# A change to a kernel

A Trainium2 kernel in Tile. Each change is traced through the code before it is run; then its result is given, and at the end why.

## The inputs

From the reference program:

~~~python
D_MODEL = 1024
BATCH = 1
SEQ = 1024
DEPTH = 2
DEC_BATCH = 1
DEC_SEQ = 512
PAST_LEN = 128
HEAD_DIM = 64
CONV_WIDTH = D_MODEL // 2
CONV_K = 3
SWA_HEADS = D_MODEL // 128
SWA_KV_HEADS = SWA_HEADS // 4
WINDOW = 128
AX_HEADS = D_MODEL // 128
AX_KV_HEADS = AX_HEADS // 4
DIFF_HEADS = D_MODEL // 256
MEM_HEADS = 4
N_MEM = 256
GRID_W = 64
Q_BLOCK = 128
ROPE_THETA = 10000.0
EPS = 1e-6
NEG = -1e30
SWA_Q = SWA_HEADS * HEAD_DIM
SWA_KV = SWA_KV_HEADS * HEAD_DIM
AX_Q = AX_HEADS * HEAD_DIM
AX_KV = AX_KV_HEADS * HEAD_DIM
DIFF_QK = 2 * DIFF_HEADS * HEAD_DIM
DIFF_V = DIFF_HEADS * 2 * HEAD_DIM
MEM_WIDTH = MEM_HEADS * HEAD_DIM
MIX_WIDTH = CONV_WIDTH + SWA_Q + MEM_WIDTH
EVEN_SPLITS = (CONV_WIDTH, CONV_WIDTH, CONV_WIDTH, SWA_Q, SWA_KV, SWA_KV, MEM_WIDTH, MIX_WIDTH)
ODD_SPLITS = (AX_Q, AX_KV, AX_KV, DIFF_QK, DIFF_QK, DIFF_V, MEM_WIDTH, MIX_WIDTH)
IN_WIDTH = sum(EVEN_SPLITS)
N_EVEN = (DEPTH + 1) // 2
N_ODD = DEPTH // 2
_drawn_inputs = setup_inputs
def setup_inputs(seed: int = 0) -> dict:
    key = jax.random.key(seed)
    ks = jax.random.split(key, 18)
    f32 = jnp.float32
    nrm = lambda k, shp, sc: jax.random.normal(k, shp, f32) * sc
    gain = lambda k, shp: 1.0 + 0.02 * jax.random.normal(k, shp, f32)
    return {
        'x_prompt': nrm(ks[0], (BATCH, SEQ, D_MODEL), 1.0),
        'x_sample': nrm(ks[1], (DEC_BATCH, DEC_SEQ, D_MODEL), 1.0),
        'mem_prompt': nrm(ks[2], (BATCH, N_MEM, D_MODEL), 1.0),
        'mem_sample': nrm(ks[3], (DEC_BATCH, N_MEM, D_MODEL), 1.0),
        'norm_g': gain(ks[4], (DEPTH, D_MODEL)),
        'w_in': nrm(ks[5], (DEPTH, D_MODEL, IN_WIDTH), D_MODEL ** -0.5),
        'w_out': nrm(ks[6], (DEPTH, MIX_WIDTH, D_MODEL), MIX_WIDTH ** -0.5),
        'mem_norm_g': gain(ks[7], (DEPTH, D_MODEL)),
        'w_mem_kv': nrm(ks[8], (DEPTH, D_MODEL, 2 * MEM_WIDTH), D_MODEL ** -0.5),
        'mem_qk_g': gain(ks[9], (DEPTH, 2, HEAD_DIM)),
        'conv_w': nrm(ks[10], (N_EVEN, CONV_K, CONV_WIDTH), CONV_K ** -0.5),
        'swa_qk_g': gain(ks[11], (N_EVEN, 2, HEAD_DIM)),
        'swa_sink': nrm(ks[12], (N_EVEN, SWA_HEADS), 0.5),
        'ax_qk_g': gain(ks[13], (N_ODD, 2, HEAD_DIM)),
        'diff_qk_g': gain(ks[14], (N_ODD, 2, HEAD_DIM)),
        'diff_lambda': nrm(ks[15], (N_ODD, 4, HEAD_DIM), 0.1),
        'diff_subln_g': gain(ks[16], (N_ODD, 2 * HEAD_DIM)),
    }
def setup_inputs(seed=0):
    import zlib
    import numpy as np
    out = dict(_drawn_inputs(seed))
    spreads = {}
    factors = {'norm_g': 3.167,
     'mem_norm_g': 8.0,
     'mem_qk_g': 8.0,
     'swa_qk_g': 8.0,
     'swa_sink': 8.0,
     'ax_qk_g': 8.0,
     'diff_qk_g': 8.0,
     'diff_subln_g': 8.0}
    for name, (base, spread) in spreads.items():
        noise = np.random.default_rng([zlib.crc32(name.encode()), seed]).standard_normal(out[name].shape)
        drawn = base * np.exp(spread * noise) if base else spread * noise
        out[name] = __import__('jax').numpy.asarray(drawn.astype(out[name].dtype))
    for name, factor in factors.items():
        out[name] = (out[name] * factor).astype(out[name].dtype)
    return out
~~~

## The kernel

This version passes the check below. Parts that the changes do not touch are left out, as marked.

~~~python
import math
from contextlib import ExitStack
import concourse.bass as bass
import concourse.tile as tile
from concourse import mybir
from concourse._compat import with_exitstack
from concourse.masks import make_identity
F32 = mybir.dt.float32
BF16 = mybir.dt.bfloat16
F32R = mybir.dt.float32r
ACTF = mybir.ActivationFunctionType
ALU = mybir.AluOpType
AXL = mybir.AxisListType
PSUM = bass.MemoryType.PSUM
DRAM = bass.MemoryType.DRAM
D = 1024
KT = D // 128
HD = 64
WINDOW = 128
GRID_W = 64
EPS = 1e-6
NEG = -1e30
TMAX = 1024
GROUPS = {"p": 1024, "s": 512}
# ... lines 25 to 33 left out
CHUNKS = [L0_CHUNKS, L1_CHUNKS]
BUF_TABLE = {
# ... lines 36 to 39 left out
TABS = ["swa_q", "swa_k", "ax_q", "ax_k", "diff_q", "diff_k"]
def in_order(tc, chains):
# ... lines 42 to 48 left out
    for tiles in chains.values():
        prev = None
        for _, ins in sorted((first[t.tensor.name] for t in tiles), key=lambda x: x[0]):
            if prev is not None and prev is not ins:
                tc.add_manual_dep(
# ... lines 54 to 59 left out
def trunk_kernel(ctx: ExitStack, tc: tile.TileContext, a: dict, dbg=None):
    nc = tc.nc
    const = ctx.enter_context(tc.tile_pool(name="const", bufs=1))
    sb = ctx.enter_context(tc.tile_pool(name="sb", bufs=1))
    dr = ctx.enter_context(tc.tile_pool(name="dr", bufs=1, space=DRAM))
    psum = ctx.enter_context(tc.tile_pool(name="psum", bufs=1, space=PSUM))
    BUFS = dict(BUF_TABLE)
    chains = {}
    def ring(pool, shape, dt, tag, nm, stream=""):
        t = pool.tile(shape, dt, tag=tag, name=nm, bufs=BUFS[tag])
        chains.setdefault((tag, stream), []).append(t)
        return t
    def bw(nm):
        return ring(sb, [128, 512], F32, "bw", nm)
    def aw(nm):
        return ring(sb, [128, 512], F32, "aw", nm)
    def et(nm):
        return ring(sb, [128, 1024], F32, "e", nm)
    def small(n, nm):
        return sb.tile([128, n], F32, tag="sm", name=nm, bufs=BUFS["sm"])
    def smalla(n, nm):
        return ring(sb, [128, n], F32, nm, nm)
    def tabt(n, nm):
        return ring(sb, [128, 256], F32, "tb", nm)[:, 0:n]
    def f32(ap):
        return ap.bitcast(F32)
    def dma(out, in_):
        nc.sync.dma_start(
            out=f32(out) if out.dtype == F32R else out, in_=f32(in_) if in_.dtype == F32R else in_
        )
    ident_r = const.tile([128, 128], F32R, name="ident_r")
    ident = f32(ident_r)
    ident0 = ring(sb, [128, 256], F32, "tb", "ident0")[:, 0:128]
    make_identity(nc, ident0)
    nc.vector.tensor_copy(out=ident_r, in_=ident0)
    mhalf = const.tile([128, 16], F32, name="mhalf")
    nc.vector.memset(mhalf, -0.5)
    ones = const.tile([128, 2], F32, name="ones")
    nc.vector.memset(ones, 1.0)
    wmask = const.tile([128, 2, 128], F32, name="wmask")
    nsink = const.tile([128, 8], F32, name="nsink")
    convw = const.tile([128, 4, 3], F32, name="convw")
    mg = const.tile([128, 2, 2, HD], F32, name="mg")
    gsub = const.tile([128, 1], F32, name="gsub")
    lamb = const.tile([128, 1], F32, name="lamb")
    lam_init = 0.8 - 0.6 * math.exp(-0.3 * 1)
    CW = const.tile([128, 4, 3], F32, name="convw_half")
    def load_constants():
        nc.sync.dma_start(out=wmask, in_=a["wmask"].rearrange("s p j -> p s j"))
        nc.sync.dma_start(out=nsink, in_=a["swa_sink"][0].partition_broadcast(128))
        nc.vector.tensor_scalar(out=nsink, in0=nsink, scalar1=-1.0, scalar2=None, op0=ALU.mult)
        nc.sync.dma_start(out=convw, in_=a["conv_w"])
        nc.sync.dma_start(out=mg, in_=a["mem_qk_g"].partition_broadcast(128))
        nc.sync.dma_start(out=gsub, in_=a["diff_subln_g"].rearrange("o p -> p o"))
        nc.vector.tensor_scalar(out=gsub, in0=gsub, scalar1=0.5 * (1.0 - lam_init), scalar2=None, op0=ALU.mult)
        lv = tabt(4 * HD, "lv").rearrange("p (k d) -> p k d", k=4)
        nc.sync.dma_start(out=lv, in_=a["diff_lambda"][0].partition_broadcast(128))
        lpr = tabt(2 * HD, "lpr").rearrange("p (a d) -> p a d", a=2)
        nc.vector.tensor_tensor(out=lpr, in0=lv[:, 0:4:2, :], in1=lv[:, 1:4:2, :], op=ALU.mult)
        ls = small(2, "ls")
        nc.vector.tensor_reduce(out=ls, in_=lpr, axis=AXL.X, op=ALU.add)
        nc.scalar.activation(out=ls, in_=ls, func=ACTF.Exp)
        nc.vector.tensor_tensor(out=lamb, in0=ls[:, 0:1], in1=ls[:, 1:2], op=ALU.subtract)
        nc.vector.tensor_scalar(out=lamb, in0=lamb, scalar1=lam_init, scalar2=None, op0=ALU.add)
        nc.vector.tensor_scalar(out=CW, in0=convw, scalar1=0.5, scalar2=None, op0=ALU.mult)
    tab = {}
    def rope_table(nm, tag="xh"):
        i = TABS.index(nm)
        g2 = tabt(2 * HD, "g2").rearrange("p (a d) -> p a d", a=2)
        nc.sync.dma_start(out=g2, in_=a["rope_g"][i].partition_broadcast(128))
        cs = ring(sb, [128, 1024], F32, tag, "cs").rearrange("p (t a d) -> p t a d", t=8, a=2)
        nc.sync.dma_start(out=cs, in_=a["rope"][1 if nm.startswith("ax") else 0])
        nc.gpsimd.tensor_tensor(
            out=cs, in0=cs, in1=g2.unsqueeze(1).to_broadcast([128, 8, 2, HD]), op=ALU.mult
        )
        tab[nm] = dr.tile([128, 8, 2, HD], F32, name=f"tab_{nm}")
        nc.sync.dma_start(out=tab[nm], in_=cs)
    S = {}
    for g, T in GROUPS.items():
        for l in range(2):
            hq = {0: [("q", 0), ("q", 1), ("mq", 0)], 1: [("q", 0), ("q", 1), ("dq", 0), ("dq", 1), ("dk", 0), ("dk", 1), ("mq", 0)]}[l]
            for k in hq:
                S[g, l, *k] = dr.tile([128, 4, T], F32R, name=f"st_{g}{l}{k[0]}{k[1]}")
            S[g, l, "k", 0] = dr.tile([128, 2, T], F32R, name=f"st_{g}{l}k")
            S[g, l, "v", 0] = dr.tile([128, 2, T // 128, 128], F32R, name=f"v_{g}{l}")
            S[g, l, "mk", 0] = dr.tile([128, 4, 256], F32R, name=f"mk_{g}{l}")
            S[g, l, "mv", 0] = dr.tile([128, 4, 2, 128], F32R, name=f"mv_{g}{l}")
            if l:
                for i in range(2):
                    S[g, l, "dv", i] = dr.tile([128, 2, T // 128, 256], F32R, name=f"dv_{g}{l}{i}")
            S[g, l, "zg"] = dr.tile([128, 10, T], F32, name=f"zg_{g}{l}")
            S[g, l, "y"] = dr.tile([128, 10, T], F32, name=f"y_{g}{l}")
        S[g, "x1"] = dr.tile([T, D], F32, name=f"x1_{g}")
        for l in range(2):
            S[g, l, "h"] = dr.tile([128, KT, T], F32, name=f"h_{g}{l}")
    S["m", 1, "h"] = dr.tile([128, KT, 512], F32, name="h_m1")
    def split(out_hi, out_lo, src, lo_eng):
        nc.scalar.copy(out=out_hi, in_=src)
        lo_eng.tensor_tensor(out=out_lo, in0=src, in1=f32(out_hi), op=ALU.subtract)
    def urgent(f):
        def g(*args, **kw):
            with tc.high_priority():
                return f(*args, **kw)
        return g
    def first(f):
        return f
        def g(*args, **kw):
            with tc.high_priority():
                return f(*args, **kw)
        return g
    @first
    def load_w(src, pairs):
        hi, lo = [], []
        for kp in pairs:
            lo_ = ring(sb, [128, 2, 256], F32R, "wlo", "wlo")
            h = ring(sb, [128, 2, 256], F32R, "whi", "whi")
            raw = ring(sb, [128, 2, 256], F32, "wraw", "wraw")
            dma(out=raw, in_=src[kp].rearrange("p (k n) -> p k n", k=2))
            split(h, lo_, raw, nc.vector if kp % 2 == 0 else nc.gpsimd)
            hi.append(h)
            lo.append(lo_)
        return hi, lo
    def rstd(out, ss, mul, add):
        n = ss.free_size()
        nc.vector.tensor_scalar(out=ss, in0=ss, scalar1=mul, scalar2=add, op0=ALU.mult, op1=ALU.add)
        e = mhalf[:, 0:n]
        if len(ss.shape) == 3:
            e = e.rearrange("p (a b) -> p a b", a=ss.shape[1])
        nc.gpsimd.tensor_tensor(out=out, in0=ss, in1=e, op=ALU.pow)
    BG = []
    def bg(n=1):
        for _ in range(n):
            if BG:
                with tc.high_priority():
                    BG.pop(0)()
    def norm_steps(rows, put, banks="x"):
        hh = {}
        def vec(t):
            x = ring(sb, [128, 1024], F32, "xh", "x")
            dma(out=x, in_=rows[t])
            sq = bw("sqx").bitcast(BF16)
            ss = small(1, "ss")
            nc.scalar.activation(out=sq, in_=x, func=ACTF.Square, accum_out=ss)
            rs = small(1, "rs")
            rstd(rs, ss, 1.0 / D, EPS)
            nc.vector.tensor_scalar(out=x, in0=x, scalar1=rs, scalar2=None, op0=ALU.mult)
            hh[t] = x
        def tr(t, q):
            ps = ring(psum, [128, 4, 128], F32, banks, "hT")
            for k in range(4):
                kk = 4 * q + k
                nc.tensor.transpose(ps[:, k, :], hh[t][:, kk * 128:(kk + 1) * 128], ident)
            put(t, q, ps)
        v = [lambda t=t: vec(t) for t in range(4)]
        x = [lambda t=t, q=q: tr(t, q) for t in range(4) for q in range(2)]
        return [v[0], v[1], v[2], x[0], x[1], v[3], x[2], x[3], x[4], x[5], x[6], x[7]]
    def new_h():
        return [[None, None] for _ in range(4)]
    def times_gain(out, ps, gain, q):
        nc.vector.tensor_tensor(
            out=out, in0=ps, in1=gain[:, 4 * q:4 * q + 4].unsqueeze(2).to_broadcast([128, 4, 128]), op=ALU.mult
        )
    def put_act(hs, gain):
        def put(t, q, ps):
            hg = bw("hg").rearrange("p (k t) -> p k t", k=4)
            times_gain(hg, ps, gain, q)
            for i in range(2):
                if t == 0:
                    hs[2 * q + i][:] = [ring(sb, [128, 2, 512], F32R, "act", f"h{j}") for j in range(2)]
                hi, lo = hs[2 * q + i]
                sl = slice(t * 128, (t + 1) * 128)
                src = hg[:, 2 * i:2 * i + 2, :]
                nc.scalar.copy(out=hi[:, :, sl], in_=src)
                nc.vector.tensor_tensor(out=lo[:, :, sl], in0=src, in1=f32(hi[:, :, sl]), op=ALU.subtract)
        return put
    def put_dram(dst, tok0, gain):
        def put(t, q, ps):
            ht = ring(sb, [128, 512], F32, "stk", "ht").rearrange("p (k t) -> p k t", k=4)
            times_gain(ht, ps, gain, q)
            dma(out=dst[:, 4 * q:4 * q + 4, tok0 + t * 128:tok0 + (t + 1) * 128], in_=ht)
        return put
    def load_act(src, pairs):
        out = []
        for kp in pairs:
            lo = ring(sb, [128, 2, 512], F32R, "act", "alo")
            hi = ring(sb, [128, 2, 512], F32R, "act", "ahi")
            dma(out=lo, in_=src[:, 2 * kp:2 * kp + 2, :])
            for i in range(2):
                split(hi[:, i, :], lo[:, i, :], f32(lo[:, i, :]), nc.vector)
            out.append((hi, lo))
        return out
    def mm_a(out, hs, sl, w, mid=None):
        whi, wlo = w
        n = 2 * len(hs)
        for k in range(n):
            hi, lo = hs[k // 2]
            h, l_ = hi[:, k % 2, sl], lo[:, k % 2, sl]
            wh, wl = whi[k // 2][:, k % 2, :], wlo[k // 2][:, k % 2, :]
            nc.tensor.matmul(out=out, lhsT=h, rhs=wh, start=(k == 0), stop=False)
            nc.tensor.matmul(out=out, lhsT=h, rhs=wl, start=False, stop=False)
            nc.tensor.matmul(out=out, lhsT=l_, rhs=wh, start=False, stop=(k == n - 1))
            if mid and k == n // 4:
                mid()
    def mm_b(out, hs, w, csl, mid=None):
        whi, wlo = w
        n = 2 * len(hs)
        for k in range(n):
            hi, lo = hs[k // 2]
            h, l_ = hi[:, k % 2, :], lo[:, k % 2, :]
            wh, wl = whi[k // 2][:, k % 2, csl], wlo[k // 2][:, k % 2, csl]
            nc.tensor.matmul(out=out, lhsT=wh, rhs=h, start=(k == 0), stop=False)
            nc.tensor.matmul(out=out, lhsT=wh, rhs=l_, start=False, stop=False)
            nc.tensor.matmul(out=out, lhsT=wl, rhs=h, start=False, stop=(k == n - 1))
            if mid and k == n // 4:
                mid()
    TAIL = []
    RATE = [1]
    STACK = []
    def stack_now():
        while STACK:
            STACK.pop(0)()
    def flush(n=0):
        if n == 0:
            with tc.high_priority():
                stack_now()
        while len(TAIL) > n:
            with tc.high_priority():
                TAIL.pop(0)()
    def between(keep=2):
        if len(TAIL) > keep:
            flush(len(TAIL) - 1)
        else:
            bg(RATE[0])
    def store_stack(t, nh, dst, h0, tok):
        for hp in range(nh // 2):
            st = ring(sb, [128, 2, 2, 128], F32R, "stk", "stk")
            src = t[:, :, 2 * hp:2 * hp + 2, :]
            nc.scalar.copy(out=st[:, :, :, 0:HD], in_=src)
            nc.gpsimd.tensor_tensor(out=st[:, :, :, HD:128], in0=src, in1=f32(st[:, :, :, 0:HD]), op=ALU.subtract)
            def tail(st=st, hp=hp):
                ps = ring(psum, [128, 2, 2, 128], F32R, "x", "stT")
                for h in range(2):
                    for tt in range(2):
                        nc.tensor.transpose(ps[:, h, tt, :], st[:, tt, h, :], ident_r)
                ev = bw("stev").bitcast(F32R).rearrange("p (h t) -> p h t", h=2)
                nc.scalar.copy(out=ev, in_=f32(ps).rearrange("p h t d -> p h (t d)"))
                dma(out=dst[:, h0 + 2 * hp:h0 + 2 * hp + 2, tok:tok + 256], in_=ev)
            TAIL.append(tail)
    @first
    def prep(ps, nh, dst, h0, tok, table=None, gain=None, query=False):
        raw = bw("raw")[:, 0:2 * nh * HD].rearrange("p (t h d) -> p t h d", t=2, h=nh)
        nc.scalar.copy(out=raw, in_=ps)
        sq = bw("sq")[:, 0:2 * nh * HD].rearrange("p (t h d) -> p t h d", t=2, h=nh)
        nc.scalar.activation(out=sq, in_=raw, func=ACTF.Square)
        stack_now()
        ss = small(2 * nh, "ss").rearrange("p (t h) -> p t h", t=2)
        nc.vector.tensor_reduce(out=ss, in_=sq, axis=AXL.X, op=ALU.add)
        rs = small(2 * nh, "rs").rearrange("p (t h) -> p t h", t=2)
        if query:
            rstd(rs, ss, 1.0, HD * EPS)
        else:
            rstd(rs, ss, 1.0 / HD, EPS)
        nc.vector.tensor_tensor(
            out=raw, in0=raw, in1=rs.unsqueeze(3).to_broadcast([128, 2, nh, HD]), op=ALU.mult
        )
        if gain is not None:
            nc.gpsimd.tensor_tensor(
                out=raw, in0=raw,
                in1=gain.unsqueeze(1).unsqueeze(1).to_broadcast([128, 2, nh, HD]), op=ALU.mult,
            )
            STACK.append(lambda: store_stack(raw, nh, dst, h0, tok))
            return
        t0 = tok // 128
        tb = tabt(4 * HD, "tb").rearrange("p (t a d) -> p t a d", t=2, a=2)
        dma(out=tb, in_=tab[table][:, t0:t0 + 2])
        t2 = sq
        for i in range(2):
            o, n = slice(32 * i, 32 * i + 32), slice(32 - 32 * i, 64 - 32 * i)
            nc.gpsimd.tensor_tensor(
                out=t2[:, :, :, o], in0=raw[:, :, :, n],
                in1=tb[:, :, 1, o].unsqueeze(2).to_broadcast([128, 2, nh, 32]), op=ALU.mult,
            )
        nc.gpsimd.tensor_tensor(
            out=raw, in0=raw, in1=tb[:, :, 0, :].unsqueeze(2).to_broadcast([128, 2, nh, HD]), op=ALU.mult
        )
        nc.vector.tensor_tensor(out=raw, in0=raw, in1=t2, op=ALU.add)
        STACK.append(lambda: store_stack(raw, nh, dst, h0, tok))
    @first
    def put_v(ps, nh, d, dst, t0):
        n = min(nh, 128 // d)
        for h in range(0, nh, n):
            vt = ring(sb, [128, 512], F32R, "stk", "vt")[:, 0:4 * n * d].rearrange("p (h t e) -> p h t e", h=n, t=2)
            hi = vt[:, :, :, 0:d]
            src = ps[:, :, h:h + n, :].rearrange("p t h d -> p h t d")
            nc.scalar.copy(out=hi, in_=src)
            nc.vector.tensor_tensor(out=vt[:, :, :, d:2 * d], in0=src, in1=f32(hi), op=ALU.subtract)
            dma(out=dst[:, h:h + n, t0:t0 + 2, :], in_=vt)
    @first
    def silu2(ps, nm):
        th = bw(nm)
        nc.scalar.activation(out=th, in_=ps, func=ACTF.Tanh, scale=0.5)
        nc.vector.scalar_tensor_tensor(out=th, in0=th, scalar=1.0, in1=ps, op0=ALU.add, op1=ALU.mult)
        return th
    def rows_of(src, hf=0):
        return [src[(4 * hf + t) * 128:(4 * hf + t + 1) * 128, :] for t in range(4)]
    def load_half(g, l, hf):
        return load_act(S[g, l, "h"][:, :, hf * 512:(hf + 1) * 512], range(4))
    def load_h(g, l):
        return [load_half(g, l, hf) for hf in range(GROUPS[g] // 512)]
    def in_proj(g, l, hs, ids, ahead=None, hfs=None):
        T = GROUPS[g]
        hfs = range(T // 512) if hfs is None else hfs
        nt = T // 128
        for ci in ids:
            kind, i = CHUNKS[l][ci]
            if ahead and ci == ids[-1]:
                ahead()
            w = load_w(a["w_in"][l, ci], range(4))
            if kind in ("z", "gch", "gbz"):
                if kind == "gch":
                    inner = [bw("inner") for _ in range(T // 512)]
                    INNER[g] = inner
                if kind == "gbz":
                    conv_cols(g, i, INNER[g])
                for hf in hfs:
                    tsl = slice(hf * 512, (hf + 1) * 512)
                    p0 = ring(psum, [128, 512], F32, "d", "pb0")
                    mm_b(p0, hs[hf], w, slice(0, 128), lambda: between(0))
                    if kind == "gch":
                        gc = bw("gc")
                        nc.scalar.copy(out=gc, in_=p0)
                    elif kind == "gbz":
                        cv = CONV[g][hf]
                        nc.vector.tensor_tensor(out=cv, in0=p0, in1=cv, op=ALU.mult)
                    else:
                        z0 = silu2(p0, "z0")
                        dma(out=S[g, l, "zg"][:, i, tsl], in_=z0)
                    p1 = ring(psum, [128, 512], F32, "d", "pb1")
                    mm_b(p1, hs[hf], w, slice(128, 256), lambda: between(0))
                    if kind == "gch":
                        nc.vector.tensor_tensor(out=inner[hf], in0=p1, in1=gc, op=ALU.mult)
                    else:
                        z1 = silu2(p1, "z1")
                        if kind == "gbz":
                            yc = bw("yc")
                            nc.gpsimd.tensor_tensor(out=yc, in0=z1, in1=cv, op=ALU.mult)
                            dma(out=S[g, l, "y"][:, i, tsl], in_=yc)
                        else:
                            dma(out=S[g, l, "zg"][:, i + 1, tsl], in_=z1)
                flush()
                continue
            for tp in [2 * hf + i for hf in hfs for i in range(2)]:
                ps = ring(psum, [128, 2, 256], F32, "d", "pa")
                for t in range(2):
                    tt = 2 * tp + t
                    start = (g, l, ci) == ("p", 0, 0) and tp < 2
                    mm_a(
                        ps[:, t, :], hs[tt // 4], slice((tt % 4) * 128, (tt % 4 + 1) * 128), w,
                        (lambda: (flush(2), bg(3))) if start else between,
                    )
                tok = tp * 256
                if kind in ("q", "dq", "dk", "mq"):
                    p4 = ps.rearrange("p t (h d) -> p t h d", d=HD)
                    base = {"q": "swa" if l == 0 else "ax", "dq": "diff", "dk": "diff", "mq": ""}[kind]
                    if kind == "mq":
                        prep(p4, 4, S[g, l, "mq", 0], 0, tok, gain=mg[:, l, 0, :], query=True)
                    elif kind == "dk":
                        prep(p4, 4, S[g, l, "dk", i], 0, tok, table="diff_k")
                    else:
                        prep(p4, 4, S[g, l, kind, i], 0, tok, table=base + "_q", query=True)
                elif kind == "kv":
                    put_v(ps[:, :, 128:256].rearrange("p t (h d) -> p t h d", d=HD), 2, HD, S[g, l, "v", 0], 2 * tp)
                    prep(
                        ps[:, :, 0:128].rearrange("p t (h d) -> p t h d", d=HD), 2, S[g, l, "k", 0], 0, tok,
                        table=("swa" if l == 0 else "ax") + "_k",
                    )
                elif kind == "dv":
                    put_v(ps.rearrange("p t (h d) -> p t h d", d=128), 2, 128, S[g, l, "dv", i], 2 * tp)
    INNER, CONV = {}, {}
    def conv_cols(g, c, inner):
        n = len(inner)
        out = []
        for hf in range(n):
            x = inner[hf]
            cv = bw("cv")
            nc.gpsimd.tensor_scalar(
                out=cv, in0=x, scalar1=convw[:, c, 1:2], scalar2=0.5, op0=ALU.mult, op1=ALU.mult
            )
            wl, wr = CW[:, c, 0:1], CW[:, c, 2:3]
            nc.vector.scalar_tensor_tensor(
                out=cv[:, 1:512], in0=x[:, 0:511], scalar=wl, in1=cv[:, 1:512], op0=ALU.mult, op1=ALU.add)
            nc.vector.scalar_tensor_tensor(
                out=cv[:, 0:511], in0=x[:, 1:512], scalar=wr, in1=cv[:, 0:511], op0=ALU.mult, op1=ALU.add)
            if hf > 0:
                nc.vector.scalar_tensor_tensor(
                    out=cv[:, 0:1], in0=inner[hf - 1][:, 511:512], scalar=wl, in1=cv[:, 0:1],
                    op0=ALU.mult, op1=ALU.add)
            if hf < n - 1:
                nc.vector.scalar_tensor_tensor(
                    out=cv[:, 511:512], in0=inner[hf + 1][:, 0:1], scalar=wr, in1=cv[:, 511:512],
                    op0=ALU.mult, op1=ALU.add)
            out.append(cv)
        CONV[g] = out
    def mem_rows():
        return [a[f"mem_{g}"][t * 128:(t + 1) * 128, :] for g in "ps" for t in range(2)]
    def mem_kv(l, hs, ahead=None):
        for ci in range(2):
            if ahead and ci:
                ahead()
            w = load_w(a["w_mem_kv"][l, ci], range(4))
            for gi, g in enumerate("ps"):
                ps = ring(psum, [128, 2, 256], F32, "d", "pm")
                for t in range(2):
                    tt = 2 * gi + t
                    mm_a(
                        ps[:, t, :], hs, slice(tt * 128, (tt + 1) * 128), w,
                        (lambda: (flush(2), bg(2))),
                    )
                p4 = ps.rearrange("p t (h d) -> p t h d", d=HD)
                if ci == 0:
                    prep(p4, 4, S[g, l, "mk", 0], 0, 0, gain=mg[:, l, 1, :])
                else:
                    put_v(p4, 4, HD, S[g, l, "mv", 0], 0)
    def load_q(src, shape):
        out = []
        for i, nm in enumerate(("qhh", "qll")):
            t = ring(sb, shape, F32R, nm, nm)
            for r in range(2):
                dma(out=t[64 * r:64 * r + 64], in_=src(slice(64 * i, 64 * i + 64)))
            out.append(t)
        return out
    def scores(out, q2, k):
        nc.tensor.matmul(out=out, lhsT=q2[0], rhs=k, start=True, stop=False)
        nc.tensor.matmul(out=out, lhsT=q2[1], rhs=k, start=False, stop=True)
    def pt_split(ps):
        n = ps.free_size()
        hi = ring(sb, [128, 512], F32R, "pthi", "pthi")[:, 0:n]
        lo = ring(sb, [128, 512], F32R, "ptlo", "ptlo")[:, 0:n]
        nc.scalar.copy(out=hi, in_=ps)
        nc.vector.tensor_tensor(out=lo, in0=ps, in1=f32(hi), op=ALU.subtract)
        return hi, lo
    def fold(o, nm):
        n = o.free_size()
        t = aw(nm)[0:64, 0:n]
        nc.scalar.copy(out=t, in_=o[64:128])
        return t
    def finish_gqa(g, l, o, c0, tok):
        zg = aw("zg")[:, 0:256].rearrange("p (c t) -> p c t", c=2)
        dma(out=zg, in_=S[g, l, "zg"][:, c0:c0 + 2, tok:tok + 128])
        t = fold(o.rearrange("p h t -> p (h t)"), "of").rearrange("p (h t) -> p h t", h=4)
        y = aw("yo")[:, 0:256].rearrange("p (c t) -> p c t", c=2)
        for r in range(2):
            nc.vector.tensor_tensor(
                out=y[64 * r:64 * r + 64], in0=o[0:64, r:4:2, :], in1=t[:, r:4:2, :], op=ALU.add
            )
        nc.gpsimd.tensor_tensor(out=y, in0=y, in1=zg, op=ALU.mult)
        dma(out=S[g, l, "y"][:, c0:c0 + 2, tok:tok + 128], in_=y)
    def load_kv(g, l, j):
        T = GROUPS[g]
        k = ring(sb, [128, 1024], F32R, "k", "k")[:, 0:T]
        dma(out=k, in_=S[g, l, "k", 0][:, j, :])
        v = ring(sb, [128, 8, 128], F32R, "v", "v")[:, 0:T // 128, :]
        dma(out=v, in_=S[g, l, "v", 0][:, j])
        return k, v
    @urgent
    def swa(g, j):
        T = GROUPS[g]
        nt = T // 128
        k, v = load_kv(g, 0, j)
        for qt in range(nt):
            tok = qt * 128
            q2 = load_q(lambda r: S[g, 0, "q", j][r, :, tok:tok + 128], [128, 4, 128])
            b0, b1 = max(qt - 1, 0), min(qt + 2, nt)
            nb = b1 - b0
            W = nb * 128
            es = []
            for hp in range(2):
# ... lines 537 to 550 left out
                nc.vector.tensor_tensor(out=nm, in0=nm, in1=ns, op=ALU.min)
                nc.vector.tensor_tensor(out=sk, in0=nm, in1=ns, op=ALU.subtract)
                nc.scalar.activation(out=sk, in_=sk, func=ACTF.Exp)
                e = et("e").rearrange("p (i k) -> p i k", i=2)[:, :, 0:W]
# ... lines 555 to 577 left out
    def softmax(s, e, su, nm):
        nc.vector.tensor_reduce(out=nm, in_=s, axis=AXL.X, op=ALU.max, negate=True)
        for j in range(s.shape[1]):
            nc.scalar.activation(
                out=e[:, j, :], in_=s[:, j, :], func=ACTF.Exp, bias=nm[:, j:j + 1], accum_out=su[:, j:j + 1],
            )
# ... lines 584 to 602 left out
    def ax(g, j):
        T = GROUPS[g]
# ... lines 605 to 607 left out
        for qt in range(nt):
            tok = qt * 128
            q2 = load_q(lambda r: S[g, 1, "q", j][r, :, tok:tok + 128], [128, 4, 128])
            o = ring(psum, [128, 4, 128], F32, "o", "o")
            for hp in range(2):
                es = []
                for i in range(2):
# ... lines 615 to 619 left out
                    for n in range(T // 512):
                        c = e[:, n * 512:(n + 1) * 512]
                        nc.gpsimd.tensor_scalar(
                            out=c, in0=c, scalar1=f[:, n:n + 1], scalar2=0.5, op0=ALU.mult, op1=ALU.mult
                        )
                    es.append(e)
                for kc in range(nt // 2):
                    ps = ring(psum, [128, 2, 2, 128], F32, "t", "pT", "A")
                    for b in range(2):
                        kb = (2 * kc + b) * 128
                        for i in range(2):
                            nc.tensor.transpose(ps[:, b, i, :], es[i][:, kb:kb + 128], ident)
                    hi, lo = pt_split(ps.rearrange("p b i t -> p (b i t)"))
                    for b in range(2):
                        for n, x in enumerate((hi, lo)):
                            nc.tensor.matmul(
                                out=o[:, 2 * hp:2 * hp + 2, :].rearrange("p i t -> p (i t)"),
# ... lines 637 to 642 left out
    def diff(g, hd, half=None):
        T = GROUPS[g]
# ... lines 645 to 652 left out
        for i in range(2):
            v = ring(sb, [128, 8, 128], F32R, "v", "v")[:, 0:nt, :]
            dma(out=v, in_=S[g, 1, "dv", hd // 2][:, hd % 2, :, i * 128:(i + 1) * 128])
            vs.append(v)
        for qp2 in range(nt // 2) if half is None else (2 * half, 2 * half + 1):
            tok = qp2 * 256
            q2 = load_q(
                lambda r: S[g, 1, "dq", hd // 2][r, 2 * (hd % 2):2 * (hd % 2) + 2, tok:tok + 256], [128, 2, 256]
            )
            zg = aw("zg")[:, 0:256]
            dma(out=zg, in_=S[g, 1, "zg"][:, 4 + hd, tok:tok + 256])
            aa = []
            for t in range(2):
# ... lines 666 to 675 left out
                for n in range(T // 512):
                    c0, c1 = (x[:, n * 512:(n + 1) * 512] for x in e2)
                    nc.gpsimd.tensor_scalar(
                        out=c1, in0=c1, scalar1=fs[1][:, n:n + 1], scalar2=lamb, op0=ALU.mult, op1=ALU.mult
                    )
                    nc.vector.scalar_tensor_tensor(
                        out=c0, in0=c0, scalar=fs[0][:, n:n + 1], in1=c1, op0=ALU.mult, op1=ALU.subtract
                    )
                aa.append(e2[0])
            o = ring(psum, [128, 512], F32, "o", "o")[:, 0:256]
            for kc in range(nt // 2):
                ps = ring(psum, [128, 2, 2, 128], F32, "t", "pT", "A")
                for b in range(2):
                    kb = (2 * kc + b) * 128
                    for t in range(2):
                        nc.tensor.transpose(ps[:, b, t, :], aa[t][:, kb:kb + 128], ident)
                hi, lo = pt_split(ps.rearrange("p b i t -> p (b i t)"))
                for b in range(2):
                    vh, vl = (v[:, 2 * kc + b, :] for v in vs)
                    sl = slice(b * 256, (b + 1) * 256)
                    first, last = kc == 0 and b == 0, kc == nt // 2 - 1 and b == 1
                    nc.tensor.matmul(out=o, lhsT=vh, rhs=hi[:, sl], start=first, stop=False)
                    nc.tensor.matmul(out=o, lhsT=vh, rhs=lo[:, sl], start=False, stop=False)
                    nc.tensor.matmul(out=o, lhsT=vl, rhs=hi[:, sl], start=False, stop=last)
            sq = aw("osq")[:, 0:256]
            nc.scalar.activation(out=sq, in_=o, func=ACTF.Square)
# ... lines 702 to 709 left out
            )
            nc.gpsimd.tensor_tensor(out=s4, in0=s4, in1=mhalf[:, 0:4], op=ALU.pow)
            rb = aw("rb")[:, 0:256]
            pr = ring(psum, [128, 512], F32, "t", "rbT", "A")
            for t in range(2):
                sl = slice(t * 128, (t + 1) * 128)
                nc.vector.tensor_scalar(
                    out=rb[:, sl], in0=ident, scalar1=0.0, scalar2=s4[:, 2 * t:2 * t + 1],
                    op0=ALU.mult, op1=ALU.add,
                )
                nc.tensor.transpose(pr[:, sl], rb[:, sl], ident)
            y = aw("yo")[:, 0:256]
            nc.scalar.activation(out=y, in_=o, func=ACTF.Copy, scale=gsub)
            nc.vector.tensor_tensor(out=y, in0=y, in1=pr[:, 0:256], op=ALU.mult)
            nc.gpsimd.tensor_tensor(out=y, in0=y, in1=zg, op=ALU.mult)
            dma(out=S[g, 1, "y"][:, 4 + hd, tok:tok + 256], in_=y)
    @urgent
    def mem_attn(g, l, half=None, ys=None):
        T = GROUPS[g]
        for c in range(2):
            ks, vs = [], []
            k2 = ring(sb, [128, 1024], F32R, "k", "k")[:, 0:512].rearrange("p (h t) -> p h t", h=2)
            dma(out=k2, in_=S[g, l, "mk", 0][:, 2 * c:2 * c + 2, :])
            v2 = ring(sb, [128, 8, 128], F32R, "v", "v")[:, 0:4, :].rearrange("p (h t) d -> p h t d", h=2)
            dma(out=v2, in_=S[g, l, "mv", 0][:, 2 * c:2 * c + 2])
            for qb in range(T // 512) if half is None else (half,):
                tok = qb * 512
                zg = aw("zg")
                dma(out=zg, in_=S[g, l, "zg"][:, 8 + c, tok:tok + 512])
                y = aw("yo")
                for i in range(2):
                    h = 2 * c + i
                    q2 = load_q(lambda r: S[g, l, "mq", 0][r, h, tok:tok + 512], [128, 512])
                    e = et("e").rearrange("p (t k) -> p t k", t=4)
                    su = smalla(4, "su")
# ... lines 745 to 751 left out
                    for t in range(4):
                        nc.gpsimd.tensor_scalar(
                            out=e[:, t, :], in0=e[:, t, :], scalar1=su[:, t:t + 1], scalar2=0.5, op0=ALU.mult, op1=ALU.mult
                        )
# ... lines 756 to 766 left out
                if ys:
                    nc.vector.tensor_tensor(out=y, in0=y, in1=zg, op=ALU.mult)
                    split(ys[0][:, c, :], ys[1][:, c, :], y, nc.vector)
                else:
                    nc.gpsimd.tensor_tensor(out=y, in0=y, in1=zg, op=ALU.mult)
                    dma(out=S[g, l, "y"][:, 8 + c, tok:tok + 512], in_=y)
    Y_ORDER = {("p", 0): (2, 3, 4, 0, 1), ("s", 0): (2, 3, 0, 1, 4), ("p", 1): range(5), ("s", 1): range(5)}
    def load_y(g, l, hf, part=slice(0, 5)):
        return load_act(S[g, l, "y"][:, :, hf * 512:(hf + 1) * 512], Y_ORDER[g, l][part])
    def out_proj(g, l, hf, ys, ahead=None):
        T = GROUPS[g]
        src = a[f"x_{g}"] if l == 0 else S[g, "x1"]
        dst = S[g, "x1"] if l == 0 else a[f"out_{g}"]
        for ci in range(4):
            if ahead and ci == 3:
                ahead()
            w = load_w(a["w_out"][l, ci], Y_ORDER[g, l])
            for tp in range(2):
                ps = ring(psum, [128, 2, 256], F32, "d", "po")
                for t in range(2):
                    tt = 2 * tp + t
                    mm_a(ps[:, t, :], ys, slice(tt * 128, (tt + 1) * 128), w, lambda: between(0))
                rows = slice(hf * 512 + tp * 256, hf * 512 + (tp + 1) * 256)
                cols = slice(ci * 256, (ci + 1) * 256)
                xr = bw("xr").rearrange("p (t n) -> p t n", t=2)
                dma(out=xr, in_=src[rows, cols].rearrange("(t p) n -> p t n", p=128))
                nc.vector.tensor_tensor(out=xr, in0=ps, in1=xr, op=ALU.add)
                dma(out=dst[rows, cols].rearrange("(t p) n -> p t n", p=128), in_=xr)
    nxt = {}
    def ahead(key, load):
        def f():
            if key:
                flush()
            bg(len(BG))
            nxt[key] = load()
        return f
    hm, hp = new_h(), [new_h(), new_h()]
    gains = const.tile([128, 4, KT], F32, name="gains")
    dma(out=gains, in_=a["gains"])
    g0, g1, gm0, gm1 = (gains[:, i, :] for i in range(4))
    BG.extend(norm_steps(mem_rows(), put_act(hm, gm0), "s"))
    bg(12)
    BG.extend(norm_steps(rows_of(a["x_p"]), put_act(hp[0], g0), "s"))
    bg(3)
    rope_table("swa_k", "e")
    rope_table("swa_q", "e")
    load_constants()
    mem_kv(0, hm)
    bg(12)
    BG.extend(norm_steps(rows_of(a["x_p"], 1), put_act(hp[1], g0), "s"))
    BG.extend(norm_steps(rows_of(a["x_s"]), put_dram(S["s", 0, "h"], 0, g0)))
    BG.extend(norm_steps(mem_rows(), put_dram(S["m", 1, "h"], 0, gm1)))
    BG.extend([lambda n=n: rope_table(n) for n in TABS[2:]])
    in_proj("p", 0, hp, range(0, 3))
    swa("p", 0)
    in_proj("p", 0, hp, range(3, 5))
    swa("p", 1)
    in_proj("p", 0, hp, range(5, 7))
    mem_attn("p", 0)
    in_proj("p", 0, hp, range(7, 15), ahead("y0", lambda: load_y("p", 0, 0, slice(0, 4))))
    out_proj("p", 0, 0, nxt["y0"] + load_y("p", 0, 0, slice(4, 5)), ahead("y1", lambda: load_y("p", 0, 1)))
    BG.extend(norm_steps(rows_of(S["p", "x1"]), put_dram(S["p", 1, "h"], 0, g1)))
    bg(3)
    out_proj("p", 0, 1, nxt["y1"], ahead("m", lambda: load_act(S["m", 1, "h"], range(4))))
    BG.extend(norm_steps(rows_of(S["p", "x1"], 1), put_dram(S["p", 1, "h"], 512, g1)))
    bg(3)
    mem_kv(1, nxt["m"], ahead("hp", lambda: load_h("p", 1)))
    hp = nxt["hp"]
    in_proj("p", 1, hp, range(0, 3))
    ax("p", 0)
    in_proj("p", 1, hp, range(3, 5))
    ax("p", 1)
    in_proj("p", 1, hp, range(5, 9))
    diff("p", 0)
    diff("p", 1, 0)
    in_proj("p", 1, hp, range(9, 12))
    in_proj("p", 1, hp, range(12, 15), ahead("hs", lambda: load_h("s", 0)), hfs=[0])
    hs = nxt["hs"]
    in_proj("s", 0, hs, range(0, 3))
    swa("s", 0)
    in_proj("s", 0, hs, range(3, 5))
    diff("p", 1, 1)
    swa("s", 1)
    in_proj("s", 0, hs, range(5, 7))
    ym0 = [ring(sb, [128, 2, 512], F32R, "xh", f"ym{i}") for i in range(2)]
    mem_attn("s", 0, ys=ym0)
    in_proj("s", 0, hs, range(7, 15), ahead("h1", lambda: load_half("p", 1, 1)))
    in_proj("p", 1, [None, nxt["h1"]], range(12, 13), ahead("ys", lambda: load_y("s", 0, 0, slice(0, 4))), hfs=[1])
    diff("p", 2, 0)
    diff("p", 3, 0)
    mem_attn("p", 1, 0)
    out_proj("s", 0, 0, nxt["ys"] + [ym0])
    flush()
    bg(len(BG))
    hs = [new_h()]
    BG.extend(norm_steps(rows_of(S["s", "x1"]), put_act(hs[0], g1)))
    bg(3)
    RATE[0] = 2
    in_proj("p", 1, [None, nxt["h1"]], range(13, 15), ahead("", lambda: None), hfs=[1])
    RATE[0] = 1
    diff("p", 2, 1)
    diff("p", 3, 1)
    mem_attn("p", 1, 1)
    in_proj("s", 1, hs, range(0, 3))
    ax("s", 0)
    in_proj("s", 1, hs, range(3, 5))
    ax("s", 1)
    in_proj("s", 1, hs, range(5, 9))
    diff("s", 0)
    diff("s", 1)
    in_proj("s", 1, hs, range(9, 15))
    diff("s", 2)
    diff("s", 3)
    ym = [ring(sb, [128, 2, 512], F32R, "xh", f"ym{i}") for i in range(2)]
    mem_attn("s", 1, ys=ym)
    out_proj("p", 1, 0, load_y("p", 1, 0), ahead("y1", lambda: load_y("p", 1, 1)))
    out_proj("p", 1, 1, nxt["y1"], ahead("ys", lambda: load_y("s", 1, 0, slice(0, 4))))
    out_proj("s", 1, 0, nxt["ys"] + [ym])
    in_order(tc, chains)
    if dbg:
        for nm, key in dbg.items():
            dma(out=a[nm], in_=S[key].bitcast(F32))
def host_arrays(inputs):
    import numpy as np
    f = {k: np.asarray(v) for k, v in inputs.items()}
    axp = np.concatenate([np.arange(0, 16), np.arange(32, 48), np.arange(16, 32), np.arange(48, 64)])
    swap = np.concatenate([np.arange(32, 64), np.arange(0, 32)])
    def heads(base, n, perm=None):
        perm = np.arange(64) if perm is None else perm
        return np.concatenate([base + 64 * h + perm for h in range(n)])
    def cols(l, kind, i):
        r = np.arange
        if l == 0:
            off = {"q": 1536, "k": 2048, "v": 2176, "mq": 2304, "z": 2560}
        else:
            off = {"q": 0, "k": 512, "v": 640, "dq": 768, "dk": 1280, "dv": 1792, "mq": 2304, "z": 2560}
        perm = axp if l else None
        if kind == "q":
            return heads(off["q"] + 256 * i, 4, perm)
# ... lines 906 to 914 left out
    def pieces(w, idx):
        k = w.shape[0]
        return w[:, idx].reshape(k // 256, 2, 128, 256).transpose(0, 2, 1, 3).reshape(k // 256, 128, 512)
# ... lines 918 to 940 left out
    def angles(p, dim):
        inv = np.float32(10000.0) ** (-np.arange(0, dim, 2, dtype=np.float32) / np.float32(dim))
        return p.astype(np.float32)[:, None] * inv.astype(np.float32)[None, :]
    a1 = angles(pos, HD)
    a2 = np.concatenate([angles(pos // GRID_W, HD // 2), angles(pos % GRID_W, HD // 2)], axis=1)
    rope = []
    for an in (a1, a2):
        c, s = np.cos(an).astype(np.float32), np.sin(an).astype(np.float32)
        t = np.stack([np.concatenate([c, c], 1), np.concatenate([-s, s], 1)], axis=1)
        rope.append(t.reshape(8, 128, 2, HD).transpose(1, 0, 2, 3))
    out["rope"] = np.stack(rope)
    i, j = np.arange(128)[:, None], np.arange(128)[None, :]
    out["wmask"] = np.stack([np.where(j >= i, 0.0, NEG), np.where(j <= i, 0.0, NEG)]).astype(np.float32)
    return {k: np.ascontiguousarray(v) for k, v in out.items()}
_OUTS = [("out_p", (1024, D)), ("out_s", (512, D))]
def build(arrays, dbg=None, dbg_shapes=None):
# ... lines 957 to 959 left out
    for n, v in arrays.items():
        a[n] = nc.dram_tensor(f"in_{n}_dram", v.shape, mybir.dt.from_np(v.dtype), kind="ExternalInput").ap()
    for i, (n, shape) in enumerate(_OUTS):
        a[n] = nc.dram_tensor(f"out_{i}_dram", shape, F32, kind="ExternalOutput").ap()
    for n, shape in (dbg_shapes or {}).items():
        a[n] = nc.dram_tensor(n, shape, F32, kind="ExternalOutput").ap()
# ... lines 966 to 968 left out
def kernel(**inputs):
    from concourse.bass_utils import run_bass_kernel_spmd as _run
    arrays = host_arrays(inputs)
    nc = build(arrays)
    r = _run(nc, [{f"in_{n}_dram": v for n, v in arrays.items()}], core_ids=[0])
    got = [r.results[0][f"out_{i}_dram"] for i in range(len(_OUTS))]
    return tuple(x.reshape((1,) + x.shape) for x in got)
~~~

## The check

Each version is built for the chip and then run in the instruction-level simulator with its race detector on. The run must end, and the outputs must be finite and agree with the reference within bounds. A version can fail by a data race, a semaphore race, a deadlock, NaN or inf, wrong values, a read of memory that it has not written, or a refusal by the build. The simulator fills memory that was never written with NaN and refuses most reads of bytes that still belong to an earlier tile. Tile gives a tile its slot at its first write; tiles of one tag take their slots in the order in which the code first writes them, while other ready work may be reordered; a deadlock over slots is found when the kernel is built.

## Change 1, to the kernel above

~~~diff
--- before.py
+++ after.py
@@ -808,10 +808,7 @@
     bg(12)
     BG.extend(norm_steps(rows_of(a["x_p"]), put_act(hp[0], g0), "s"))
     bg(3)
-    rope_table("swa_k", "e")
-    rope_table("swa_q", "e")
-    load_constants()
-    mem_kv(0, hm)
+    mem_kv(0, hm, lambda: (rope_table("swa_k", "e"), rope_table("swa_q", "e"), load_constants()))
     bg(12)
     BG.extend(norm_steps(rows_of(a["x_p"], 1), put_act(hp[1], g0), "s"))
     BG.extend(norm_steps(rows_of(a["x_s"]), put_dram(S["s", 0, "h"], 0, g0)))
@@ -861,7 +858,7 @@
     hs = [new_h()]
     BG.extend(norm_steps(rows_of(S["s", "x1"]), put_act(hs[0], g1)))
     bg(3)
-    RATE[0] = 2
+    RATE[0] = 1
     in_proj("p", 1, [None, nxt["h1"]], range(13, 15), ahead("", lambda: None), hfs=[1])
     RATE[0] = 1
     diff("p", 2, 1)
~~~

### Trace

1. The hunks.
   - Hunk 1 removes the standalone `rope_table("swa_k", "e")`, `rope_table("swa_q", "e")` and `load_constants()`. It passes them as the `ahead` argument of `mem_kv(0, hm, ...)`. Touched: tags "tb", "e", "sm"; const tiles `wmask`, `nsink`, `convw`, `mg`, `gsub`, `lamb`, `CW`; DRAM tiles `tab["swa_k"]`, `tab["swa_q"]`.
   - Hunk 2 sets `RATE[0]` to 1 instead of 2 before the layer-1 "p" call over `range(13, 15)`. Touched: how many BG steps each `between` pops.

2. When does `ahead` run inside `mem_kv`? The lines are `for ci in range(2):` and `if ahead and ci: ahead()`. Trip ci=0: `ci` is 0, so nothing is called; `load_w` and both groups run. Trip ci=1: the lambda runs, then `load_w`. All three moved calls are therefore emitted after the whole of trip 0.

3. What does trip 0 read? For g="p" (gi=0, tt 0 and 1) and g="s" (gi=1, tt 2 and 3), four `mm_a` calls use `hm`. Each mid callback is `flush(2), bg(2)`. The BG steps are the `x_p` norm steps, which read `gains` and `ident`; both are written earlier, `gains` by `dma(out=gains, in_=a["gains"])`. These close.

4. After the matmuls, trip 0 calls `prep(p4, 4, S[g, l, "mk", 0], 0, 0, gain=mg[:, l, 1, :])`. Is the multiplication by the gain deferred through `STACK`, or emitted at once? In `prep`, under `if gain is not None:`, `nc.gpsimd.tensor_tensor(out=raw, in0=raw, in1=gain.unsqueeze(1)...)` is a direct call. Only `store_stack` goes to `STACK`. The read of `mg[:, 0, 1, :]` is thus emitted in trip 0, twice: once for "p" and once for "s".

5. Who writes `mg` before that? `mg = const.tile([128, 2, 2, HD], ...)` only names the tile. The one printed writer is `nc.sync.dma_start(out=mg, in_=a["mem_qk_g"].partition_broadcast(128))`, inside `load_constants`. Before the change that call stood ahead of `mem_kv`; now it runs at ci=1. No earlier printed line calls `load_constants`.

6. Could dependency tracking put the DMA first? Tile orders accesses from the traced program order. With the read traced first, the pair read-of-`mg` / DMA-into-`mg` is write-after-read, so the DMA is made to wait for the read. No schedule that keeps this edge feeds the gain into the multiplication. Since a tile gets its slot at its first write, the first read of `mg` also precedes the tile's own placement. Its bytes have been written by nobody under that name.

7. What would follow from the bytes? Never-written SBUF holds NaN in the simulator, so `raw`, the stored `mk` keys and then the memory attention of layer 0 would be poisoned. The read itself comes before any such NaN reaches an output.

8. The other moved constants. `wmask` and `nsink` serve `swa`, part of which is left out, but its first call follows `mem_kv`. `convw` and `CW` serve `conv_cols`, `gsub` and `lamb` serve `diff`, all later. `tab["swa_k"]` and `tab["swa_q"]` are read in `prep` with a `table`, first from `in_proj("p", 0, hp, range(0, 3))`, after `mem_kv` returns. Only `mg` is read too early. Trip 1 takes the `put_v` branch and needs no gain.

9. Ring order for the moved tiles: "tb" still goes ident0, g2, g2, lv, lpr, and both `cs` tiles still precede the first `et`. Nothing in trip 0 uses "tb" or "e", because `prep` returns before `tabt` when a gain is given. This closes.

10. Hunk 2: can `hs[0]` be incomplete at `in_proj("s", 1, hs, ...)`? `norm_steps` yields 12 steps and `bg(3)` leaves 9. Chunk 13 pops some at rate 1. At chunk 14 `ci == ids[-1]` runs `ahead("", ...)`: the empty key skips `flush()`, but `bg(len(BG))` drains the remainder whatever the rate was. All eight `tr` steps are emitted before the s-side layer-1 projections. "act" tiles are allocated only by x[0] and x[1] (t == 0), in the same ring order as before, and no other "act" allocation lies between. Only the interleaving of short-lived "bw" tiles shifts, so this hunk changes timing alone.

11. Weighing. Hunk 2 looks harmless. Hunk 1 makes the gain multiplication of `prep`, in trip 0 of `mem_kv(0, ...)`, read `mg` ahead of its only write, on every schedule. The first failure forecast is the unwritten read. NaN further on would be its consequence, and a refusal at build time for the same read is the less likely label.

Verdict before the run: it reads memory that it has not written, or goes out of bounds (chance of passing: 2 in 100).

### Result

The version read memory that it had not written, or went out of bounds.

~~~text
RuntimeError: Attempt to read data for sbuf tensor mg_80 (id: 13) accessed memory that's uninitialized
~~~

## Trying a fix

Steps 4 to 6 found this: the message's `mg_80` is the const tile `mg`, read uninitialized by the gain multiplication in trip 0 of `mem_kv`. A repair must load `mg` before the first gain multiplication in `mem_kv`; moving that one DMA beside `gains` does so and leaves the other calls deferred.

~~~diff
--- before.py
+++ after.py
@@ -110,5 +110,4 @@
         nc.vector.tensor_scalar(out=nsink, in0=nsink, scalar1=-1.0, scalar2=None, op0=ALU.mult)
         nc.sync.dma_start(out=convw, in_=a["conv_w"])
-        nc.sync.dma_start(out=mg, in_=a["mem_qk_g"].partition_broadcast(128))
         nc.sync.dma_start(out=gsub, in_=a["diff_subln_g"].rearrange("o p -> p o"))
         nc.vector.tensor_scalar(out=gsub, in0=gsub, scalar1=0.5 * (1.0 - lam_init), scalar2=None, op0=ALU.mult)
@@ -804,4 +803,5 @@
     gains = const.tile([128, 4, KT], F32, name="gains")
     dma(out=gains, in_=a["gains"])
+    nc.sync.dma_start(out=mg, in_=a["mem_qk_g"].partition_broadcast(128))
     g0, g1, gm0, gm1 = (gains[:, i, :] for i in range(4))
     BG.extend(norm_steps(mem_rows(), put_act(hm, gm0), "s"))
~~~

The only printed write of `mg` now precedes every `prep` with a gain, so each read waits for the DMA. `mg` keeps its own const slot, so no space is added. The other constants and both rope tables are still written before their printed readers. The remaining risk is slot order: the deferred `ls` in tag "sm" and the `cs` tiles in "e" now meet trip 0's tiles, whose buffer counts are left out. That looks small. Chance of passing: 90 in 100.

The patched version passed the check.

The run confirms the patched version in the simulator; it was not run on a chip. The patch cures the fault and gives up only the deferral of the `mg` load. No other printed place needs mending. The forecast's "now meet trip 0's tiles" is false for `cs`: as step 9 says, nothing in trip 0 uses "e". For "sm" it guessed at left-out counts. The `RATE` hunk was not tested alone.

## Why change 1 failed

The rule is that a tile's write must stand before its first read in program order, because dependency tracking follows the traced order. It follows from how Tile orders accesses, and the run bears it out. Before the change, the call of `load_constants()` ahead of `mem_kv(0, hm)` kept that order.

A chip would be harmed: the layer-0 memory keys would be scaled by whatever bytes that SBUF held, with nothing to correct them (not run).

The trace in hindsight. The forecast was right, and by the real cause. Step 4 decided it, by separating the immediate gain multiplication from the deferred `store_stack`; steps 2 and 5 supplied the callback's trip and the sole writer.

Step 10 says that only "bw" interleaving shifts; that rests on the kind of chunk 13 in `CHUNKS`, which is left out: a chunk that goes through `prep` would shift "sm" tiles too. The patched version keeps the second hunk, `RATE[0] = 1`, and passes the check with it. Step 7's later NaN was never reached, since the run stopped at the read.

To carry over. When setup calls are moved into a callback, find the exact loop trip on which the callback fires and check that every constant it writes is first read after that point, telling immediate reads from deferred ones.
